# A change to a kernel

A Trainium2 kernel in Tile. Each change is traced through the code before it is run; then its result is given, and at the end why.

## The inputs

From the reference program:

~~~python
D_MODEL = 1024
BATCH = 1
SEQ = 256
DEPTH = 2
MEM_LEN = 256
EPS = 1e-6
D_FF = 2816
CONV_WIDTH = 3
CONV_CH = D_MODEL // 2
SWA_HEADS = 8
SWA_KV_HEADS = 2
SWA_HEAD_DIM = 64
WINDOW = 128
MOBA_HEADS = 8
MOBA_KV_HEADS = 4
MOBA_HEAD_DIM = D_MODEL // MOBA_HEADS
MOBA_BLOCK = 256
MOBA_TOPK = 3
MOBA_Q_CHUNK = 16
REL_BUCKETS = 32
REL_MAX_DIST = 128
REL_HEADS = SWA_HEADS
XA_HEADS = 4
XA_HEAD_DIM = 128
XA_W = XA_HEADS * XA_HEAD_DIM
N_EVEN = (DEPTH + 1) // 2
N_ODD = DEPTH // 2
SWA_Q_W = SWA_HEADS * SWA_HEAD_DIM
SWA_KV_W = SWA_KV_HEADS * SWA_HEAD_DIM
EVEN_IN = 3 * CONV_CH + SWA_Q_W + 2 * SWA_KV_W
EVEN_MIX = CONV_CH + SWA_Q_W
MOBA_Q_W = MOBA_HEADS * MOBA_HEAD_DIM
MOBA_KV_W = MOBA_KV_HEADS * MOBA_HEAD_DIM
ODD_IN = MOBA_Q_W + 2 * MOBA_KV_W
kernel_name = 'hybrid_shortconv_swa_moba_macaron'
_drawn_inputs = setup_inputs
def setup_inputs(seed: int = 0) -> dict:
    key = jax.random.key(seed)
    ks = jax.random.split(key, 32)
    f32 = jnp.float32
    def w(k, shape, fan_in):
        return jax.random.normal(k, shape, f32) * fan_in ** -0.5
    def gain(k, shape):
        return 1.0 + 0.02 * jax.random.normal(k, shape, f32)
    return {
        'x': jax.random.normal(ks[0], (BATCH, SEQ, D_MODEL), f32),
        'mem': jax.random.normal(ks[1], (BATCH, MEM_LEN, D_MODEL), f32),
        'ffn1_norm': gain(ks[2], (DEPTH, D_MODEL)),
        'ffn1_w_gate': w(ks[3], (DEPTH, D_MODEL, D_FF), D_MODEL),
        'ffn1_w_up': w(ks[4], (DEPTH, D_MODEL, D_FF), D_MODEL),
        'ffn1_w_down': w(ks[5], (DEPTH, D_FF, D_MODEL), D_FF),
        'mix_norm': gain(ks[6], (DEPTH, D_MODEL)),
        'ev_w_in': w(ks[7], (N_EVEN, D_MODEL, EVEN_IN), D_MODEL),
        'ev_conv_w': w(ks[8], (N_EVEN, CONV_WIDTH, CONV_CH), CONV_WIDTH),
        'ev_sinks': 0.5 * jax.random.normal(ks[9], (N_EVEN, SWA_HEADS), f32),
        'ev_w_out': w(ks[10], (N_EVEN, EVEN_MIX, D_MODEL), EVEN_MIX),
        'od_w_in': w(ks[11], (N_ODD, D_MODEL, ODD_IN), D_MODEL),
        'od_w_out': w(ks[12], (N_ODD, MOBA_Q_W, D_MODEL), MOBA_Q_W),
        'rel_bias': 0.2 * jax.random.normal(ks[13], (REL_BUCKETS, REL_HEADS), f32),
        'xa_norm': gain(ks[14], (DEPTH, D_MODEL)),
        'xa_w_q': w(ks[15], (DEPTH, D_MODEL, XA_W), D_MODEL),
        'xa_w_kv': w(ks[16], (DEPTH, D_MODEL, 2 * XA_W), D_MODEL),
        'xa_w_o': w(ks[17], (DEPTH, XA_W, D_MODEL), XA_W),
        'mem_norm': gain(ks[18], (D_MODEL,)),
        'ffn2_norm': gain(ks[19], (DEPTH, D_MODEL)),
        'ffn2_w_gate': w(ks[20], (DEPTH, D_MODEL, D_FF), D_MODEL),
        'ffn2_w_up': w(ks[21], (DEPTH, D_MODEL, D_FF), D_MODEL),
        'ffn2_w_down': w(ks[22], (DEPTH, D_FF, D_MODEL), D_FF),
        'final_norm': gain(ks[23], (D_MODEL,)),
    }
def setup_inputs(seed=0):
    import zlib
    import numpy as np
    out = dict(_drawn_inputs(seed))
    spreads = {}
    factors = {'ffn1_norm': 4.157,
     'ev_sinks': 5.402,
     'xa_norm': 8.0,
     'mem_norm': 8.0,
     'ffn2_norm': 6.158,
     'final_norm': 2.901}
    for name, (base, spread) in spreads.items():
        noise = np.random.default_rng([zlib.crc32(name.encode()), seed]).standard_normal(out[name].shape)
        drawn = base * np.exp(spread * noise) if base else spread * noise
        out[name] = __import__('jax').numpy.asarray(drawn.astype(out[name].dtype))
    for name, factor in factors.items():
        out[name] = (out[name] * factor).astype(out[name].dtype)
    return out
~~~

## The kernel

This version passes the check below.

~~~python
import heapq
import math
from collections import deque
from contextlib import ExitStack
from itertools import chain
import numpy as np
import concourse.bacc as bacc
import concourse.bass as bass
import concourse.tile as tile
from concourse import mybir
from concourse.bass_utils import run_bass_kernel_spmd
from concourse.masks import make_identity
F32 = mybir.dt.float32
F32R = mybir.dt.float32r
AF = mybir.ActivationFunctionType
ALU = mybir.AluOpType
AX = mybir.AxisListType
PSUM = bass.MemoryType.PSUM
DRAM = bass.MemoryType.DRAM
P = 128
D = 1024
KT = D // P
S = 256
FF = 2816
FT = FF // P
DEPTH = 2
EPS = 1e-6
NEG = -1e30
BUCKETS = 32
MAX_DIST = 128
WINDOW = 128
XA, EARLY_XA, EARLY_OD = 3, 3, 5
WARM = 9
BLK = 8
CHUNK = 16
NTILES = 4 * (2 * KT * FT + FT * KT) + KT * 18 + KT * KT + KT * 16 + KT * KT + 2 * (KT * 12 + 4 * KT)
NORMS = ["ffn1_norm", "mix_norm", "xa_norm", "ffn2_norm"]
VCOL = {(n, l): (i * DEPTH + l) * KT for i, n in enumerate(NORMS) for l in range(DEPTH)}
VCOL["mem_norm"] = len(NORMS) * DEPTH * KT
VCOL["conv"] = VCOL["mem_norm"] + KT
NVEC = VCOL["conv"] + 3 * 4
class Stream:
    AHEAD_BLOCKS = 4
    AHEAD_CHUNKS = 3
    BUFS = 5
    def __init__(self, nc, pool, src):
        self.nc, self.pool, self.src = nc, pool, src
        self.order = []
        self.raw, self.split = {}, {}
        self.n_loaded = self.n_split = 0
        self.due = deque()
        self.n_due = 0
        self.fine = False
    def load(self, cuts=(0, CHUNK)):
        c = self.n_loaded
        t = self.raw[c] = self.pool.tile([P, CHUNK * P], F32, name="raw", bufs=4)
        self.n_loaded += 1
        for i, j in zip(cuts, cuts[1:]):
            self.nc.sync.dma_start(t[:, i * P:j * P], self.src[c][:, i * P:j * P])
            yield
    def _load_to(self, n):
        while self.n_loaded < min(n, NTILES // CHUNK):
            for _ in self.load():
                pass
    def _due_to(self, n):
        while self.n_due < min(n, NTILES // BLK):
            self.due.append(self.n_due)
            self.n_due += 1
    def fill(self, cuts=None):
        if not self.due:
            return
        cuts = cuts or ((0, BLK // 2, BLK) if self.fine else (0, BLK))
        b = self.due.popleft()
        c, o = divmod(b * BLK, CHUNK)
        self._load_to(c + 1)
        raw = self.raw[c][:, o * P:(o + BLK) * P]
        hi = self.pool.tile([P, BLK * P], F32R, name="whi", bufs=self.BUFS)
        lo = self.pool.tile([P, BLK * P], F32R, name="wlo", bufs=self.BUFS)
        for i, j in zip(cuts, cuts[1:]):
            at = slice(i * P, j * P)
            self.nc.scalar.activation(hi[:, at], raw[:, at], AF.Copy)
            self.nc.vector.tensor_tensor(lo[:, at], raw[:, at], hi[:, at].bitcast(F32), op=ALU.subtract)
        self.split[b] = (hi, lo)
        self.split.pop(b - self.BUFS, None)
        self.n_split = b + 1
    def flush(self):
        while self.due:
            self.fill()
    def take(self, name, layer, row, col, n=1):
        i = len(self.order)
        for k in range(n):
            self.order.append((name, layer, row, col + k * P, 1) if n == 1 else
                              (name, layer, row, col + k % 2 * 2 * P + k // 2, 2))
        b, o = divmod(i, BLK)
        assert o + n <= BLK and n in (1, 4)
        self._load_to(b * BLK // CHUNK + 1 + self.AHEAD_CHUNKS)
        self._due_to(b + 1 + self.AHEAD_BLOCKS)
        while self.n_split <= b:
            self.fill()
        hi, lo = self.split[b]
        return hi[:, o * P:(o + n) * P], lo[:, o * P:(o + n) * P]
class Order:
    def __init__(self):
        self.t = 0.0
        self.tasks = []
        self.n = 0
    def after(self, delay, fn, cost):
        heapq.heappush(self.tasks, (self.t + delay, self.n, fn, cost))
        self.n += 1
    def run(self, fillers):
        fillers = deque(fillers)
        while self.tasks or fillers:
            if self.tasks and self.tasks[0][0] <= self.t:
                self._task()
                continue
            ready = fillers[0][0]() if fillers else math.inf
            if ready <= self.t or (fillers and not self.tasks):
                _, fn, cost = fillers.popleft()
                self.t = max(self.t, ready if ready < math.inf else self.t)
                self.t += cost
                fn()
            elif self.tasks and self.tasks[0][0] <= ready:
                self.t = self.tasks[0][0]
                self._task()
            else:
                self.t = ready
    def _task(self):
        _, _, fn, cost = heapq.heappop(self.tasks)
        self.t += cost
        fn()
def always():
    return 0.0
def paired(t):
    return t.rearrange("p (b a) -> p a b", b=2)
def halves(t):
    return t.rearrange("p (b a) -> p b a", b=2)
def unpaired(ps):
    return ps.rearrange("p (a b) -> p b a", b=2)
class Split:
    def __init__(self, t):
        v = t.rearrange("p (b m a) -> p b m a", b=2, m=2)
        self.v, self.hi, self.lo = v, v[:, :, 0], v[:, :, 1]
        self.both = paired(t)
        self.high, self.low = self.both[:, :P], self.both[:, P:]
def build(nc, tc, ctx, a):
    consts = ctx.enter_context(tc.tile_pool(name="consts", bufs=1))
    wpool = ctx.enter_context(tc.tile_pool(name="wpool", bufs=1))
    act = ctx.enter_context(tc.tile_pool(name="act", bufs=1))
    psum = ctx.enter_context(tc.tile_pool(name="psum", bufs=1, space=PSUM))
    dram = ctx.enter_context(tc.tile_pool(name="dram", bufs=1, space=DRAM))
    def acc_tile():
        return psum.tile([P, 512], F32, name="acc", bufs=4)
    def sc_tile():
        return psum.tile([P, 512], F32, name="sc", bufs=2)
    def tr_tile():
        return psum.tile([P, 512], F32, name="tr", bufs=2)
    def w1():
        return act.tile([P, S], F32, name="w1", bufs=8)
    def w2():
        return act.tile([P, 512], F32, name="w2", bufs=6)
    x = consts.tile([P, KT, S], F32, name="x")
    vecs = consts.tile([P, NVEC], F32, name="vecs")
    ws = Stream(nc, wpool, a["w"])
    nc.scalar.dma_start(vecs, a["vecs"])
    pieces = chain(ws.load((0, 3, 9, CHUNK)), ws.load((0, 8, CHUNK)))
    for k, n in ((0, 1), (1, 1), (2, 2), (4, 2), (6, 2)):
        nc.sync.dma_start(x[:, k:k + n], a["xT"][:, k:k + n])
        next(pieces)
    ws._load_to(ws.AHEAD_CHUNKS)
    ident = consts.tile([P, P], F32, name="ident")
    make_identity(nc, ident)
    ones = consts.tile([P, 1], F32, name="ones")
    nc.gpsimd.memset(ones, 1.0)
    mhalf = consts.tile([P, 2], F32, name="mhalf")
    nc.gpsimd.memset(mhalf, -0.5)
    warm = act.tile([P, 2], F32, name="ms", bufs=2)
    nc.scalar.activation(warm, mhalf, AF.Silu)
    pt = tr_tile()
    for _ in range(WARM):
        nc.tensor.matmul(pt[:, :P], ident, ident, start=True, stop=True)
    pe = Order()
    def col(key, k):
        c = VCOL[key] + k
        return vecs[:, c:c + 1]
    class Normed:
        pass
    def new_normed(key, name, n_bufs, keep=False):
        n = Normed()
        n.key = key
        n.x = [None] * KT
        n.name, n.n_bufs = name, n_bufs
        n.acc = None
        n.ready = False
        n.waiting = []
        n.keep = keep
        return n
    def normed_tile(n, k, src):
        g = col(n.key, k)
        n.x[k] = x2 = Split(act.tile([P, 2 * S], F32R, name=n.name, bufs=n.n_bufs))
        nc.scalar.activation(x2.hi, halves(src), AF.Copy, scale=g)
        nc.vector.scalar_tensor_tensor(x2.lo, halves(src), g, x2.hi.bitcast(F32), op0=ALU.mult, op1=ALU.subtract)
        if not n.ready:
            squares(n, k, src)
    def squares(n, k, src):
        if k == 0:
            n.acc = act.tile([P, S], F32, name="sqacc", bufs=2)
            nc.gpsimd.tensor_tensor(n.acc, src, src, op=ALU.mult)
            return
        sq = act.tile([P, S], F32, name="sq", bufs=2)
        if k < KT - 1:
            nc.gpsimd.tensor_tensor(sq, src, src, op=ALU.mult)
            nc.gpsimd.tensor_tensor(n.acc, n.acc, sq, op=ALU.add)
        else:
            nc.scalar.activation(sq, src, AF.Square)
            nc.vector.tensor_tensor(n.acc, n.acc, sq, op=ALU.add)
    def norm_scale(n, delay=2300):
        def sums():
            pt = tr_tile()
            for t in range(2):
                nc.tensor.matmul(pt[:, t:t + 1], n.acc[:, t * P:(t + 1) * P], ones, start=True, stop=True)
            ms = act.tile([P, 2], F32, name="ms", bufs=2)
            nc.vector.tensor_scalar(ms, pt[:, :2], 1.0 / D, EPS, op0=ALU.mult, op1=ALU.add)
            n.rcol = act.tile([P, 2], F32, name="rcolm" if n.keep else "rcol", bufs=1 if n.keep else 2)
            nc.gpsimd.tensor_tensor(n.rcol, ms, mhalf, op=ALU.pow)
            pe.after(1700, spread, 120)
        def spread():
            pt = tr_tile()
            for t in range(2):
                nc.tensor.transpose(pt[:, t * P:(t + 1) * P], n.rcol[:, t:t + 1].to_broadcast([P, P]), ident)
            n.rbc = act.tile([P, S], F32, name="rbcm" if n.keep else "rbc", bufs=1 if n.keep else 2)
            nc.scalar.activation(n.rbc, pt[:, :S], AF.Copy)
            n.ready = True
            ws.fine = False
            for fn in n.waiting:
                fn()
            n.waiting = []
        pe.after(delay, sums, 250)
    def when_scaled(n, fn):
        if n.ready:
            fn()
        else:
            n.waiting.append(fn)
    def mm(ps, w, x2, start, stop):
        nc.tensor.matmul(ps, w[0], x2.both, start=start, stop=False)
        nc.tensor.matmul(ps[:, :S], w[1], x2.high, start=False, stop=stop)
    def mm_narrow(ps, w, x2, start, stop):
        nc.tensor.matmul(ps[:, :S], w[0], x2.high, start=start, stop=False)
        nc.tensor.matmul(ps[:, :S], w[0], x2.low, start=False, stop=False)
        nc.tensor.matmul(ps[:, :S], w[1], x2.high, start=False, stop=stop)
    def join(out, ps):
        nc.scalar.activation(halves(out), unpaired(ps[:, S:]), AF.Copy)
        nc.vector.tensor_tensor(halves(out), unpaired(ps[:, :S]), halves(out), op=ALU.add)
        return out
    def group(name, layer, c, n, evac):
        cell = []
        def part(ks):
            def go():
                if ks[0] == 0:
                    cell.append(acc_tile())
                ps = cell[0]
                for k in ks:
                    mm_narrow(ps, ws.take(name, layer, k * P, c), n.x[k], k == 0, k == KT - 1)
                if ks[-1] == KT - 1:
                    src = unpaired(ps[:, :S])
                    if not n.ready:
                        src = halves(w1())
                        nc.scalar.activation(src, unpaired(ps[:, :S]), AF.Copy)
                    when_scaled(n, lambda: evac(src))
            return always, go, len(ks) * 327
        return [part(range(4)), part(range(4, 8))]
    def group_tok(name, layer, c, n, evac):
        ps = []
        def part(ks):
            def go():
                if ks[0] == 0:
                    ps.extend(acc_tile() for _ in range(2))
                for k in ks:
                    wh, wl = (paired(w) for w in ws.take(name, layer, k * P, c, 4))
                    for t in range(2):
                        xh, xl = (n.x[k].v[:, t, h] for h in range(2))
                        nc.tensor.matmul(ps[t], xh, wh, start=k == 0, stop=False)
                        nc.tensor.matmul(ps[t], xh, wl, start=False, stop=False)
                        nc.tensor.matmul(ps[t], xl, wh, start=False, stop=k == KT - 1)
                if ks[-1] == KT - 1:
                    when_scaled(n, lambda: evac(ps))
            return always, go, len(ks) * 1300
        return [part(range(k, k + 2)) for k in range(0, KT, 2)]
    def add_to_x(j, part, nxt):
        nc.vector.tensor_tensor(halves(x[:, j]), part, halves(x[:, j]), op=ALU.add)
        normed_tile(nxt, j, x[:, j])
    def split_tile(src):
        x2 = Split(act.tile([P, 2 * S], F32R, name="h", bufs=FT))
        nc.scalar.activation(x2.hi, halves(src), AF.Copy)
        nc.vector.tensor_tensor(x2.lo, halves(src), x2.hi.bitcast(F32), op=ALU.subtract)
        return x2
    def to_tokens(out):
        def go():
            for u in range(2):
                for c in range(2):
                    pt = tr_tile()
                    for k in range(4):
                        nc.tensor.transpose(pt[:, k * P:(k + 1) * P], x[:, 4 * c + k, u * P:(u + 1) * P], ident)
                    nc.scalar.activation(out[:, u, c * 512:(c + 1) * 512], pt, AF.Copy)
        return go
    def ffn(which, layer, n, nxt, first=False, last=False):
        h = [None] * FT
        cur = {}
        def gates():
            for f in range(3):
                cur[f, 0] = acc_tile()
            for k in range(KT):
                for f in range(3):
                    w = ws.take(f"{which}_w_gate", layer, k * P, f * P)
                    mm(cur[f, 0], w, n.x[k], k == 0, k == KT - 1)
            for f in range(3):
                cur[f, 0] = join(w1(), cur[f, 0])
        def gate_up(f, part, ks):
            def go():
                if ks[0] == 0:
                    cur[f, part] = acc_tile()
                ps = cur[f, part]
                w = f"{which}_w_{'up' if part else 'gate'}"
                for k in ks:
                    mm(ps, ws.take(w, layer, k * P, f * P), n.x[k], k == 0, k == KT - 1)
                if ks[-1] == KT - 1:
                    cur[f, part] = join(w1(), ps)
                    if part == 1:
                        when_scaled(n, lambda: evac(f, cur[f, 0], cur[f, 1]))
            return always, go, len(ks) * 327
        def evac(f, g, u):
            nc.vector.tensor_tensor(g, g, n.rbc, op=ALU.mult)
            nc.scalar.activation(g, g, AF.Silu)
            ws.fill()
            nc.vector.tensor_tensor(u, g, u, op=ALU.mult)
            ws.fill()
            h[f] = split_tile(u)
            ws.flush()
        def down(j):
            def go():
                ps = acc_tile()
                ws.fine = j == KT - 1
                for k in range(FT):
                    w = ws.take(f"{which}_w_down", layer, k * P, j * P)
                    (mm_narrow if ws.fine else mm)(ps, w, h[k], k == 0, k == FT - 1)
                t = w1()
                part = unpaired(ps[:, :S]) if ws.fine else halves(join(t, ps))
                nc.vector.scalar_tensor_tensor(halves(t), part, 0.5, halves(n.rbc), op0=ALU.mult, op1=ALU.mult)
                add_to_x(j, halves(t), nxt)
                ws.flush()
            return always, go, FT * 327
        def down_tok():
            late = 2 * (ws.BUFS - 1)
            half_r = act.tile([P, 2], F32, name="half_r", bufs=1)
            pe.after(30000, lambda: nc.vector.tensor_scalar(half_r, n.rcol, 0.5, None, op0=ALU.mult), 0)
            pss, got, mean = {}, {}, [EPS, EPS]
            def part(fs, *regions):
                c = regions[0][1] // 512
                def go():
                    for f in fs:
                        if (f, c) not in got:
                            got[f, c] = ws.take(f"{which}_w_down", layer, f * P, c * 512, 4)
                        for reg in regions:
                            u, c0, c1 = reg
                            if f == 0:
                                pss[reg] = (sc_tile if c == 1 and c1 - c0 == 512 else acc_tile)()[:, :c1 - c0]
                            ps = pss[reg]
                            wh, wl = (paired(w)[:, (c0 - c * 512) // 2:(c1 - c * 512) // 2] for w in got[f, c])
                            hh, hl = (h[f].v[:, u, m] for m in range(2))
                            nc.tensor.matmul(ps, hh, wh, start=f == 0, stop=False)
                            nc.tensor.matmul(ps, hh, wl, start=False, stop=False)
                            nc.tensor.matmul(ps, hl, wh, start=False, stop=f == FT - 1)
                    if fs[-1] == FT - 1:
                        for u, c0, c1 in regions:
                            evac_tok(u, slice(c0, c1), pss[u, c0, c1])
                return always, go, sum(len(fs) * (c1 - c0) * 654 // 512 for _, c0, c1 in regions)
            def evac_tok(u, at, ps):
                y = xtok[:, u, at]
                nc.vector.scalar_tensor_tensor(y, ps, half_r[:, u:u + 1], y, op0=ALU.mult, op1=ALU.add)
                ss = act.tile([P, 1], F32, name="ss", bufs=2)
                nc.scalar.activation(w2()[:, :at.stop - at.start], y, AF.Square, accum_out=ss)
                ms = act.tile([P, 1], F32, name="mean", bufs=4)
                nc.vector.tensor_scalar(ms, ss, 1.0 / D, mean[u], op0=ALU.mult, op1=ALU.add)
                mean[u] = ms
                if at.stop < D:
                    nc.gpsimd.tensor_tensor(y, y, gfin[:, at], op=ALU.mult)
                    return
                r = act.tile([P, 1], F32, name="rcol", bufs=2)
                nc.gpsimd.tensor_tensor(r, ms, mhalf[:, 0:1], op=ALU.pow)
                out = a["out"][u * P:(u + 1) * P]
                nc.scalar.activation(xtok[:, u, :512], xtok[:, u, :512], AF.Copy, scale=r)
                nc.scalar.dma_start(out[:, :512], xtok[:, u, :512])
                nc.vector.scalar_tensor_tensor(y, y, r, gfin[:, at], op0=ALU.mult, op1=ALU.mult)
                if at.start > 512:
                    y = xtok[:, u, 512:at.start]
                    nc.vector.tensor_scalar(y, y, r, None, op0=ALU.mult)
                nc.sync.dma_start(out[:, 512:], xtok[:, u, 512:])
            end = range(FT - late, FT)
            right = ((0, 512, D), (1, 512, 768), (1, 768, D))
            return [part(range(i, i + 2), (0, 0, 512), (1, 0, 512)) for i in range(0, FT, 2)] + [
                part(range(FT - late), *right)] + [part(end, reg) for reg in right]
        norm_scale(n)
        parts = (range(4), range(4, KT))
        ups = [(always, gates, 3 * KT * 327)] if first else []
        ups += [gate_up(f, part, ks) for f in range(FT) for part in range(2) for ks in parts
                if not (first and part == 0 and f < 3)]
        if last:
            xtok = act.tile([P, 2, D], F32, name="bias", bufs=1)
            gfin = act.tile([P, D], F32, name="kT", bufs=2)
            src = a["final_norm"]
            nc.sync.dma_start(gfin, bass.AP(tensor=src.tensor, offset=src.offset, ap=[[0, P], [1, D]]))
            pe.after(20000, to_tokens(xtok), 2000)
        pe.run(ups + (down_tok() if last else [down(j) for j in range(KT)]))
    def softmax(ps, spans, bias, sink):
        pr = w2()
        m = act.tile([P, 2], F32, name="m", bufs=4)
        neg = act.tile([P, 2], F32, name="neg", bufs=4)
        den = act.tile([P, 2], F32, name="den", bufs=4)
        inv = act.tile([P, 2], F32, name="inv", bufs=4)
        if bias is None:
            nc.vector.tensor_reduce(neg, ps.rearrange("p (t k) -> p t k", t=2), axis=AX.X, op=ALU.max, negate=True)
            src = ps
        else:
            for t, (a0, a1) in enumerate(spans):
                nc.vector.tensor_tensor_reduce(pr[:, a0:a1], ps[:, a0:a1], bias[:, 0 if t else P:], 1.0,
                                               NEG if sink is None else sink, ALU.add, ALU.max, m[:, t:t + 1])
            nc.vector.tensor_scalar(neg, m, -1.0, None, op0=ALU.mult)
            src = pr
        for t, (a0, a1) in enumerate(spans):
            nc.scalar.activation(pr[:, a0:a1], src[:, a0:a1], AF.Exp, bias=neg[:, t:t + 1], accum_out=den[:, t:t + 1])
        if sink is not None:
            es = act.tile([P, 2], F32, name="es", bufs=4)
            nc.scalar.activation(es, neg, AF.Exp, bias=sink)
            ws.fill()
            nc.vector.tensor_tensor(den, den, es, op=ALU.add)
        else:
            ws.fill()
        nc.vector.reciprocal(inv, den)
        for t, (a0, a1) in enumerate(spans):
            nc.vector.tensor_scalar(pr[:, a0:a1], pr[:, a0:a1], inv[:, t:t + 1], None, op0=ALU.mult)
        return pr
    CAUSAL = ((0, P), (P, 3 * P))
    FULL = ((0, S), (S, 2 * S))
    def scores(q, k, causal):
        ps = sc_tile()
        if causal:
            nc.tensor.matmul(ps[:, :P], q[:, :P], k[:, :P], start=True, stop=True)
            nc.tensor.matmul(ps[:, P:3 * P], q[:, P:], k, start=True, stop=True)
        else:
            for t in range(2):
                nc.tensor.matmul(ps[:, t * S:(t + 1) * S], q[:, t * P:(t + 1) * P], k, start=True, stop=True)
        return ps
    def turn(pr, causal):
        pt = tr_tile()
        blocks = ((0, 0), (1, 1), (2, 2)) if causal else ((0, 0), (1, 2), (2, 1), (3, 3))
        for to, at in blocks:
            nc.tensor.transpose(pt[:, to * P:(to + 1) * P], pr[:, at * P:(at + 1) * P], ident)
        n = len(blocks) * P
        out = w2()
        nc.scalar.activation(out[:, :n], pt[:, :n], AF.Copy)
        return out
    def weigh(out, v, pT, causal):
        nc.tensor.matmul(out, v(0), pT[:, :S], start=True, stop=False)
        if causal:
            nc.tensor.matmul(out[:, P:], v(1), pT[:, S:3 * P], start=False, stop=True)
        else:
            nc.tensor.matmul(out, v(1), pT[:, S:], start=False, stop=True)
    def attend(heads, done, causal, values=always):
        n = len(heads)
        state = {}
        def go_scores():
            pss = [scores(q, k, causal) for q, k, *_ in heads]
            state["p"] = [softmax(ps if not causal else ps[:, :3 * P], CAUSAL if causal else FULL, b, s)
                          for ps, (_, _, _, b, s, _) in zip(pss, heads)]
            pe.after(2600 + 1500 * n, go_turn, 250 * n)
        def go_turn():
            state["pT"] = [turn(p, causal) for p in state["p"]]
            pe.after(700 + 300 * n, go_weigh, 700 * n)
        def go_weigh():
            if values() == math.inf:
                pe.after(1500, go_weigh, 0)
                return
            out = tr_tile()[:, :S]
            for pT, (_, _, v, _, _, (r0, r1)) in zip(state["pT"], heads):
                weigh(out[r0:r1], v, pT, causal)
            done(split_tile(out))
            ws.flush()
        pe.after(900, go_scores, 660 * n if causal else 900 * n)
    def out_proj(name, layer, o, nxt, early):
        n_k = len(o)
        fillers = []
        for js, cut in ((range(0, 4), early), (range(4, 8), n_k)):
            ps = {}
            for part in (range(0, cut), range(cut, n_k)):
                if not part:
                    continue
                for j in js:
                    def ready(part=part):
                        got = [o[k] for k in part]
                        return math.inf if any(g is None for g in got) else max(g[1] for g in got)
                    def go(j=j, part=part, ps=ps):
                        if part[0] == 0:
                            ps[j] = acc_tile()
                        for k in part:
                            mm_narrow(ps[j], ws.take(name, layer, k * P, j * P), o[k][0], k == 0, k == n_k - 1)
                        if part[-1] == n_k - 1:
                            add_to_x(j, unpaired(ps[j][:, :S]), nxt)
                            ws.flush()
                    fillers.append((ready, go, len(part) * 327))
        return fillers
    line = dram.tile([2, 8, 384], F32, name="line")
    dists = dram.tile([2, P, 8, 384], F32, name="dists")
    def make_bias():
        tab = consts.tile([BUCKETS + 1, 8], F32, name="tab")
        nc.gpsimd.dma_start(tab[:BUCKETS], a["rel_bias"])
        nc.gpsimd.memset(tab[BUCKETS:BUCKETS + 1], NEG)
        sinks = consts.tile([P, 8], F32, name="sinks")
        nc.gpsimd.dma_start(sinks, bass.AP(tensor=a["ev_sinks"].tensor, offset=a["ev_sinks"].offset, ap=[[0, P], [1, 8]]))
        oh = act.tile([BUCKETS + 1, 768], F32, name="bias", bufs=1)
        nc.gpsimd.dma_start(oh, a["onehot"])
        by = act.tile([8, 768], F32, name="kT", bufs=2)
        for h in range(2):
            pt = tr_tile()
            nc.tensor.matmul(pt[:8, :384], tab, oh[:, h * 384:(h + 1) * 384], start=True, stop=True)
            nc.vector.tensor_copy(by[:, h * 384:(h + 1) * 384], pt[:8, :384])
        nc.gpsimd.dma_start(line.rearrange("w h i -> h w i"), by.rearrange("h (w i) -> h w i", w=2))
        for i in range(2):
            nc.gpsimd.dma_start(dists[i], bass.AP(tensor=line.tensor, offset=line.offset + i * 8 * 384,
                                                  ap=[[0, P], [1, 8 * 384]]).rearrange("p (h i) -> p h i", h=8))
        return sinks
    def load_bias(which):
        t = act.tile([P, 8, 256], F32, name="bias", bufs=1)
        nc.gpsimd.dma_start(t, bass.AP(tensor=dists.tensor, offset=dists.offset + which * P * 8 * 384 + 127,
                                       ap=[[8 * 384 - 1, P], [384, 8], [1, 256]]))
        return t
    def k_groups(name, layer, c, n, kT, n_heads):
        def evac(h):
            return lambda t: nc.vector.tensor_tensor(halves(kT[:, h]), t, halves(n.rbc), op=ALU.mult)
        return [f for h in range(n_heads) for f in group(name, layer, c + h * P, n, evac(h))]
    made = set()
    def v_group(name, layer, c, n, v):
        def evac(pss):
            for t, ps in enumerate(pss):
                nc.scalar.activation(v[:, t], ps, AF.Copy, scale=n.rcol[:, t:t + 1])
            made.add(id(v))
        return group_tok(name, layer, c, n, evac)
    def kv_tiles():
        return (act.tile([P, 4, S], F32, name="kT", bufs=2), act.tile([P, 2, 512], F32, name="v", bufs=2))
    def collector(o, i):
        def done(t):
            o[i] = (t, pe.t + 900)
        return done
    def even_mixer(n, nxt, bias, sinks, extra):
        kT = act.tile([P, S], F32, name="kev", bufs=1)
        v = act.tile([P, 2, P], F32, name="vev", bufs=1)
        o = [None] * 8
        def evac_k(t):
            nc.vector.tensor_tensor(halves(kT), t, halves(n.rbc), op=ALU.mult)
        def evac_v(t):
            vT = w1()
            nc.vector.tensor_tensor(halves(vT), t, halves(n.rbc), op=ALU.mult)
            def go():
                pt = tr_tile()
                for i in range(2):
                    nc.tensor.transpose(pt[:, i * P:(i + 1) * P], vT[:, i * P:(i + 1) * P], ident)
                nc.scalar.activation(v.rearrange("p t d -> p (t d)"), pt[:, :S], AF.Copy)
            pe.after(800, go, 150)
        def evac_q(i):
            def fn(t):
                q = act.tile([P, S], F32, name="q", bufs=3)
                nc.vector.scalar_tensor_tensor(halves(q), t, 64 ** -0.5, halves(n.rbc), op0=ALU.mult, op1=ALU.mult)
                heads = []
                for s in range(2):
                    r = (64 * s, 64 * s + 64)
                    h = i + 4 * s
                    heads.append((q[r[0]:r[1]], kT[r[0]:r[1]], lambda t, r=r: v[:, t, r[0]:r[1]], bias[:, h],
                                  sinks[:, h:h + 1], r))
                attend(heads, collector(o, 4 + i), True)
            return fn
        conv = {}
        def evac_c(c):
            def fn(t):
                conv[c] = act.tile([P, S], F32, name="cg", bufs=2)
                nc.vector.tensor_tensor(halves(conv[c]), t, halves(n.rbc), op=ALU.mult)
            return fn
        def evac_u(c):
            def fn(t):
                u = w1()
                nc.vector.tensor_tensor(halves(u), t, halves(n.rbc), op=ALU.mult)
                cv = act.tile([P, S + 2], F32, name="cv", bufs=2)
                nc.gpsimd.memset(cv[:, :2], 0.0)
                nc.gpsimd.tensor_tensor(cv[:, 2:], u, conv[c], op=ALU.mult)
                conv[c] = cv
            return fn
        def evac_b(c):
            def fn(t):
                cv = conv[c]
                taps = [col("conv", j * 4 + c) for j in range(3)]
                b = w1()
                nc.vector.tensor_tensor(halves(b), t, halves(n.rbc), op=ALU.mult)
                y = w1()
                nc.vector.tensor_scalar(y, cv[:, :S], taps[0], None, op0=ALU.mult)
                nc.vector.scalar_tensor_tensor(y, cv[:, 1:S + 1], taps[1], y, op0=ALU.mult, op1=ALU.add)
                nc.vector.scalar_tensor_tensor(y, cv[:, 2:S + 2], taps[2], y, op0=ALU.mult, op1=ALU.add)
                nc.vector.tensor_tensor(y, y, b, op=ALU.mult)
                collector(o, c)(split_tile(y))
                ws.flush()
            return fn
        W = "ev_w_in"
        f = group(W, 0, 2048, n, evac_k) + group(W, 0, 2176, n, evac_v)
        for i in range(4):
            f += group(W, 0, 1536 + i * P, n, evac_q(i))
        for c in range(4):
            f += group(W, 0, 512 + c * P, n, evac_c(c)) + group(W, 0, 1024 + c * P, n, evac_u(c))
            f += group(W, 0, c * P, n, evac_b(c))
        norm_scale(n)
        pe.run(f + extra + out_proj("ev_w_out", 0, o, nxt, 8))
    def odd_mixer(n, nxt, bias, extra):
        kT, v = kv_tiles()
        o = [None] * 8
        def evac_q(h):
            def fn(t):
                q = act.tile([P, S], F32, name="q", bufs=3)
                nc.vector.scalar_tensor_tensor(halves(q), t, 128 ** -0.5, halves(n.rbc), op0=ALU.mult, op1=ALU.mult)
                c = h // 2
                attend([(q, kT[:, c], lambda t: v[:, t, c * P:(c + 1) * P], bias[:, h], None, (0, P))],
                       collector(o, h), True)
            return fn
        W = "od_w_in"
        f = k_groups(W, 0, 1024, n, kT, 4) + v_group(W, 0, 1536, n, v)
        for h in range(8):
            f += group(W, 0, h * P, n, evac_q(h))
        norm_scale(n)
        pe.run(f + extra + out_proj("od_w_out", 0, o, nxt, EARLY_OD))
    def memory(layer, n, nxt, kT, v, extra):
        o = [None] * 4
        def evac_q(h):
            def fn(t):
                q = act.tile([P, S], F32, name="q", bufs=3)
                nc.vector.scalar_tensor_tensor(halves(q), t, 128 ** -0.5, halves(n.rbc), op0=ALU.mult, op1=ALU.mult)
                attend([(q, kT[:, h], lambda t: v[:, t, h * P:(h + 1) * P], None, None, (0, P))],
                       collector(o, h), False, lambda: 0.0 if id(v) in made else math.inf)
            return fn
        norm_scale(n)
        f = [group("xa_w_q", layer, h * P, n, evac_q(h)) for h in range(4)]
        f[XA:XA] = [extra]
        pe.run(list(chain(*f)) + out_proj("xa_w_o", layer, o, nxt, EARLY_XA))
    xn = lambda key: new_normed(key, "x", KT)
    n = xn(("ffn1_norm", 0))
    ws._due_to(ws.AHEAD_BLOCKS)
    for k in range(KT):
        normed_tile(n, k, x[:, k])
        if k % 2 == 0:
            ws.fill(((0, 3, 6, BLK), (0, 1, 4, BLK), (0, BLK), (0, BLK))[k // 2])
    nxt = xn(("mix_norm", 0))
    early = {}
    def biases():
        early["sinks"] = make_bias()
        early["bias"] = load_bias(0)
    mn = new_normed("mem_norm", "h", FT, keep=True)
    def load_mem():
        mem = wpool.tile([P, KT, S], F32, name="raw", bufs=4)
        nc.sync.dma_start(mem, a["memT"])
        return mem
    def mem_scale():
        mem = load_mem()
        for k in range(KT):
            squares(mn, k, mem[:, k])
        norm_scale(mn, 30000)
    pe.after(30000, biases, 0)
    pe.after(60000, mem_scale, 0)
    ffn("ffn1", 0, n, nxt, first=True)
    bias, sinks = early["bias"], early["sinks"]
    kv = {}
    def mem_keys(layer):
        kv[layer] = kv_tiles()
        pe.after(9000, lambda: [normed_tile(mn, k, m[:, k]) for m in [load_mem()] for k in range(KT)], 0)
        return k_groups("xa_w_kv", layer, 0, mn, kv[layer][0], 4)
    def mem_values(layer):
        return v_group("xa_w_kv", layer, 512, mn, kv[layer][1])
    n, nxt = nxt, xn(("xa_norm", 0))
    even_mixer(n, nxt, bias, sinks, mem_keys(0))
    bias = load_bias(1)
    n, nxt = nxt, xn(("ffn2_norm", 0))
    memory(0, n, nxt, *kv[0], mem_values(0))
    n, nxt = nxt, xn(("ffn1_norm", 1))
    ffn("ffn2", 0, n, nxt)
    n, nxt = nxt, xn(("mix_norm", 1))
    ffn("ffn1", 1, n, nxt)
    n, nxt = nxt, xn(("xa_norm", 1))
    odd_mixer(n, nxt, bias, mem_keys(1))
    n, nxt = nxt, xn(("ffn2_norm", 1))
    memory(1, n, nxt, *kv[1], mem_values(1))
    ffn("ffn2", 1, nxt, None, last=True)
    assert len(ws.order) == NTILES, (len(ws.order), NTILES)
    return ws.order
def onehot():
    dist = 255 - np.arange(384)
    n = np.maximum(dist, 0)
    exact = BUCKETS // 2
    nf = np.maximum(n, 1).astype(np.float32)
    large = exact + (np.log(nf / np.float32(exact)) / np.float32(math.log(MAX_DIST / exact))
                     * np.float32(BUCKETS - exact)).astype(np.int32)
    bucket = np.where(n < exact, n, np.minimum(large, BUCKETS - 1))
    rows = np.zeros((BUCKETS + 1, 2, 384), np.float32)
    for w, ok in enumerate(((dist >= 0) & (dist < WINDOW), dist >= 0)):
        row = np.where(ok, bucket, BUCKETS)
        rows[row, w, np.arange(384)] = 1.0
    return rows.reshape(BUCKETS + 1, 768)
def tokens_last(m):
    return np.ascontiguousarray(m.reshape(S, KT, P).transpose(2, 1, 0))
def kernel(**inputs):
    inp = {k: np.asarray(v) for k, v in inputs.items()}
    nc = bacc.Bacc("TRN2", target_bir_lowering=False, num_devices=1)
    shapes = {"w": (NTILES // CHUNK, P, CHUNK * P), "xT": (P, KT, S), "memT": (P, KT, S), "vecs": (P, NVEC), "final_norm": (1, D),
              "rel_bias": (BUCKETS, 8), "ev_sinks": (1, 8), "onehot": (BUCKETS + 1, 768)}
    a = {k: nc.dram_tensor(f"in_{k}", s, F32, kind="ExternalInput").ap() for k, s in shapes.items()}
    a["out"] = nc.dram_tensor("out", (S, D), F32, kind="ExternalOutput").ap()
    with tile.TileContext(nc, schedule_with_timeline_sim=True) as tc, ExitStack() as ctx:
        order = build(nc, tc, ctx, a)
    heads = np.concatenate([np.r_[i * 64:i * 64 + 64, (i + 4) * 64:(i + 4) * 64 + 64] for i in range(4)])
    cols = np.r_[0:1536, 1536 + heads, 2048:2304]
    rows = np.r_[0:512, 512 + heads]
    w = {k: inp[k] for k in inp if "_w_" in k}
    w["ev_w_in"] = inp["ev_w_in"][:, :, cols]
    w["ev_w_out"] = inp["ev_w_out"][:, rows]
    stream = np.empty((NTILES // CHUNK, P, CHUNK, P), inp["x"].dtype)
    for i, (name, layer, r, c, step) in enumerate(order):
        stream[i // CHUNK, :, i % CHUNK] = w[name][layer, r:r + P, c:c + P * step:step]
    vecs = [inp[n][l].reshape(KT, P) for n in NORMS for l in range(DEPTH)]
    vecs += [inp["mem_norm"].reshape(KT, P)]
    vecs += [inp["ev_conv_w"][0].reshape(12, P)]
    arrays = {
        "w": stream.reshape(shapes["w"]),
        "xT": tokens_last(inp["x"][0]),
        "memT": tokens_last(inp["mem"][0]),
        "vecs": np.ascontiguousarray(np.concatenate(vecs).T),
        "final_norm": inp["final_norm"].reshape(1, D),
        "rel_bias": np.ascontiguousarray(inp["rel_bias"]),
        "ev_sinks": np.ascontiguousarray(inp["ev_sinks"]),
        "onehot": onehot(),
    }
    r = run_bass_kernel_spmd(nc, [{f"in_{k}": v for k, v in arrays.items()}], core_ids=[0])
    return r.results[0]["out"].reshape(1, S, D)
~~~

## The check

Each version is built for the chip and then run in the instruction-level simulator with its race detector on. The run must end, and the outputs must be finite and agree with the reference within bounds. A version can fail by a data race, a semaphore race, a deadlock, NaN or inf, wrong values, a read of memory that it has not written, or a refusal by the build. The simulator fills memory that was never written with NaN and refuses most reads of bytes that still belong to an earlier tile. Tile gives a tile its slot at its first write; tiles of one tag take their slots in the order in which the code first writes them, while other ready work may be reordered; a deadlock over slots is found when the kernel is built. The race detector takes semaphore waits and drains, with what follows from them, as order. Queue order serves between TensorE's matmuls and transposes, except in the row-tile case below; on another engine it does not order a compute instruction's write after an earlier compute instruction's read, whatever the distance. It also counts as data races, when nothing orders them, two engines on one PSUM bank and 32-partition quadrant, reads included; two matmuls from different row tiles of one tiling mode into one bank and quadrant; and two Pool instructions in which different Q7 cores both read or both write the same 16 partitions, the cores being counted from each operand's start partition. A wait on an engine's compute instruction covers its earlier compute instructions. Most reads of SBUF or PSUM bytes last written under another tensor's name are refused, padding included.

## Change 1, to the kernel above

~~~diff
--- before.py
+++ after.py
@@ -421,7 +421,7 @@
             src = ps
         else:
             for t, (a0, a1) in enumerate(spans):
-                nc.vector.tensor_tensor_reduce(pr[:, a0:a1], ps[:, a0:a1], bias[:, 0 if t else P:], 1.0,
+                nc.vector.tensor_tensor_reduce(pr[:, a0:a1], ps[t], bias[:, 0 if t else P:], 1.0,
                                                NEG if sink is None else sink, ALU.add, ALU.max, m[:, t:t + 1])
             nc.vector.tensor_scalar(neg, m, -1.0, None, op0=ALU.mult)
             src = pr
@@ -469,7 +469,7 @@
         state = {}
         def go_scores():
             pss = [scores(q, k, causal) for q, k, *_ in heads]
-            state["p"] = [softmax(ps if not causal else ps[:, :3 * P], CAUSAL if causal else FULL, b, s)
+            state["p"] = [softmax([ps[:, a0:a1] for a0, a1 in CAUSAL] if causal else ps, CAUSAL if causal else FULL, b, s)
                           for ps, (_, _, _, b, s, _) in zip(pss, heads)]
             pe.after(2600 + 1500 * n, go_turn, 250 * n)
         def go_turn():
@@ -485,6 +485,55 @@
             done(split_tile(out))
             ws.flush()
         pe.after(900, go_scores, 660 * n if causal else 900 * n)
+    def attend_two(q, k2, v2, biases, sinks, done):
+        state = {}
+        def go_scores():
+            q2 = Split(act.tile([P, 2 * S], F32R, name="q2", bufs=2))
+            nc.scalar.activation(q2.hi, halves(q), AF.Copy)
+            nc.vector.tensor_tensor(q2.lo, halves(q), q2.hi.bitcast(F32), op=ALU.subtract)
+            both = [sc_tile(), sc_tile()]
+            for t in range(2):
+                ps = both[t][:, :(t + 1) * S]
+                kh, kl = (paired(k)[:, :(t + 1) * P] for k in k2)
+                qh, ql = (q2.v[:, t, m] for m in range(2))
+                nc.tensor.matmul(ps, qh, kh, start=True, stop=False)
+                nc.tensor.matmul(ps, qh, kl, start=False, stop=False)
+                nc.tensor.matmul(ps, ql, kh, start=False, stop=True)
+            state["p"] = [softmax([ps[:, :(t + 1) * S].rearrange("p (k s) -> p s k", s=2)[:, s] for t, ps in enumerate(both)],
+                                  CAUSAL, biases[s], sinks[s]) for s in range(2)]
+            pe.after(5600, go_turn, 700)
+        def go_turn():
+            first, last = tr_tile(), tr_tile()
+            for s, pr in enumerate(state["p"]):
+                for to, at in ((0, 0), (1, 1)):
+                    nc.tensor.transpose(first[:, s * S + to * P:s * S + (to + 1) * P], pr[:, at * P:(at + 1) * P], ident)
+            for s, pr in enumerate(state["p"]):
+                nc.tensor.transpose(last[:, s * P:(s + 1) * P], pr[:, 2 * P:3 * P], ident)
+            hi, lo, end = (act.tile([P, 512], F32R, name="w2", bufs=6) for _ in range(3))
+            nc.scalar.activation(hi, first, AF.Copy)
+            nc.vector.tensor_tensor(lo, first, hi.bitcast(F32), op=ALU.subtract)
+            end = Split(end)
+            nc.scalar.activation(end.hi, halves(last[:, :S]), AF.Copy)
+            nc.vector.tensor_tensor(end.lo, halves(last[:, :S]), end.hi.bitcast(F32), op=ALU.subtract)
+            state["pT"] = (paired(hi), paired(lo)), (end.high, end.low)
+            pe.after(1600, go_weigh, 1000)
+        def go_weigh():
+            out = tr_tile()
+            for t, (ph, pl) in enumerate(state["pT"]):
+                ps = out if t == 0 else out[:, S:]
+                vh, vl = v2(t)
+                nc.tensor.matmul(ps, vh, ph, start=t == 0, stop=False)
+                nc.tensor.matmul(ps, vh, pl, start=False, stop=False)
+                nc.tensor.matmul(ps, vl, ph, start=False, stop=t == 1)
+            x2 = Split(act.tile([P, 2 * S], F32R, name="h", bufs=FT))
+            for s in range(2):
+                r = slice(64 * s, 64 * s + 64)
+                src = halves(out.rearrange("p (q s) -> p s q", s=2)[r, s])
+                nc.scalar.activation(x2.hi[r], src, AF.Copy)
+                nc.vector.tensor_tensor(x2.lo[r], src, x2.hi[r].bitcast(F32), op=ALU.subtract)
+            done(x2)
+            ws.flush()
+        pe.after(1400, go_scores, 1000)
     def out_proj(name, layer, o, nxt, early):
         n_k = len(o)
         fillers = []
@@ -549,12 +598,23 @@
         def done(t):
             o[i] = (t, pe.t + 900)
         return done
-    def even_mixer(n, nxt, bias, sinks, extra):
-        kT = act.tile([P, S], F32, name="kev", bufs=1)
-        v = act.tile([P, 2, P], F32, name="vev", bufs=1)
+    def kv2_tiles():
+        k = act.tile([P, 4 * S], F32R, name="kT", bufs=2)
+        for s in range(4):
+            r = slice(64 * (1 - s % 2), 64 * (1 - s % 2) + 64)
+            nc.gpsimd.memset(k[r, s * S:(s + 1) * S].bitcast(F32), 0.0)
+        v = act.tile([P, 2 * S], F32R, name="v", bufs=2)
+        return (k[:, :2 * S], k[:, 2 * S:]), (v[:, :S], v[:, S:])
+    def even_mixer(n, nxt, bias, sinks, kv2, extra):
+        k2, v2 = kv2
         o = [None] * 8
         def evac_k(t):
+            kT = w1()
             nc.vector.tensor_tensor(halves(kT), t, halves(n.rbc), op=ALU.mult)
+            for s in range(2):
+                r, at = slice(64 * s, 64 * s + 64), slice(s * S, (s + 1) * S)
+                nc.scalar.activation(k2[0][r, at], kT[r], AF.Copy)
+                nc.vector.tensor_tensor(k2[1][r, at], kT[r], k2[0][r, at].bitcast(F32), op=ALU.subtract)
         def evac_v(t):
             vT = w1()
             nc.vector.tensor_tensor(halves(vT), t, halves(n.rbc), op=ALU.mult)
@@ -562,19 +622,15 @@
                 pt = tr_tile()
                 for i in range(2):
                     nc.tensor.transpose(pt[:, i * P:(i + 1) * P], vT[:, i * P:(i + 1) * P], ident)
-                nc.scalar.activation(v.rearrange("p t d -> p (t d)"), pt[:, :S], AF.Copy)
+                nc.scalar.activation(v2[0], pt[:, :S], AF.Copy)
+                nc.vector.tensor_tensor(v2[1], pt[:, :S], v2[0].bitcast(F32), op=ALU.subtract)
             pe.after(800, go, 150)
         def evac_q(i):
             def fn(t):
                 q = act.tile([P, S], F32, name="q", bufs=3)
                 nc.vector.scalar_tensor_tensor(halves(q), t, 64 ** -0.5, halves(n.rbc), op0=ALU.mult, op1=ALU.mult)
-                heads = []
-                for s in range(2):
-                    r = (64 * s, 64 * s + 64)
-                    h = i + 4 * s
-                    heads.append((q[r[0]:r[1]], kT[r[0]:r[1]], lambda t, r=r: v[:, t, r[0]:r[1]], bias[:, h],
-                                  sinks[:, h:h + 1], r))
-                attend(heads, collector(o, 4 + i), True)
+                attend_two(q, k2, lambda t: [v[:, t * P:(t + 1) * P] for v in v2], [bias[:, i], bias[:, i + 4]],
+                           [sinks[:, h:h + 1] for h in (i, i + 4)], collector(o, 4 + i))
             return fn
         conv = {}
         def evac_c(c):
@@ -678,7 +734,7 @@
     def mem_values(layer):
         return v_group("xa_w_kv", layer, 512, mn, kv[layer][1])
     n, nxt = nxt, xn(("xa_norm", 0))
-    even_mixer(n, nxt, bias, sinks, mem_keys(0))
+    even_mixer(n, nxt, bias, sinks, kv2_tiles(), mem_keys(0))
     bias = load_bias(1)
     n, nxt = nxt, xn(("ffn2_norm", 0))
     memory(0, n, nxt, *kv[0], mem_values(0))
~~~

### Trace

1. The hunks in order.
 - `softmax` reads `ps[t]` instead of a span of `ps`.
 - `attend` passes a list of `CAUSAL` slices.
 - `attend_two` is new. It uses tag `q2` (2 bufs of 2 KiB), two `sc` tiles, two `tr` tiles in `go_turn`, one in `go_weigh`, three `w2` tiles in F32R, and one `h`.
 - `kv2_tiles` takes `kT` and `v` slots, with Pool memsets.
 - `even_mixer` drops `kev` and `vev`, splits K and V, and calls `attend_two`.
 - The call site passes `kv2_tiles()`.

2. Does SBUF still hold? Bytes per partition:
 - consts: 8192+352+512+4·32 = 9184.
 - wpool: 32768+20480+20480 = 73728.
 - act: w1 8192, w2 12288, x 16384, h 45056, sqacc/sq/rbc 6144, rbcm 1024, bias/kT/v 24576, q 3072, q2 4096, cg 2048, cv 2112, small tags about 1024. This gives 126016.

 The sum is 208928 against 212992 (208 KiB, the usable size the Trainium skill's SBUF page gives as approximate). About 4 KB remains, so it fits.

3. Is every K byte written before the scores read it? `kv2_tiles` zeros rows 64–127 of columns 0–255 and 512–767, and rows 0–63 of columns 256–511 and 768–1023. `evac_k` with s=0 writes rows 0–63 of 0–255 (hi) and 512–767 (lo); s=1 writes rows 64–127 of the others. The two sets tile the whole [128,1024]. The zeros make one 128-row contraction give each head its own 64 rows. Covered.

4. Do the layouts agree? `paired(k)[:, :(t+1)*P]` yields column 2·key+s, and the softmax view `"p (k s) -> p s k"` undoes it. Spans are 128 for t=0 and 256 for t=1, matching (0,128) and (128,384). In `go_turn`, `first` column s·256+to·128+q is read by `paired(hi)` as column 2q+s over 256 queries. `end.high` takes 128 queries by two heads into `out[:, S:]`. Key block 1 only reaches query tile 1, as causality requires. The final split reads rows 64s..64s+63 of head s. The values are consistent.

5. PSUM accumulation in `go_weigh`: `start=t == 0` covers all 512 columns, so the t=1 matmuls add onto set bits in columns 256–511. In `go_scores` the two groups sit in separate banks. Operands are F32R on both sides with fp32 PSUM output, the same form as `group_tok`. Nothing illegal shows.

6. Tags `kT` and `v`: `by`, then k2, then layer 0's kT, layer 1's, then `gfin`, over two slots. Layer 1's tile waits for k2's readers, which finish within the even mixer. No cycle there.

7. Tag `w2` has six slots, and each pair now wants two `pr` plus three in `go_turn`. In what order does `Order` emit them? With t=0 at `norm_scale` and 1308 per group part:
 - k parts end at 2616; `sums` leads to 2866; v parts end at 5482; `spread` leads to 5602.
 - q0 first part 6910, the V transpose task 7060, q0 done 8368. scores0 is due at 9768.
 - q1 first part 9676, then the zero-cost memory load; q1 done 10984, scores1 due 12384.
 - scores0 runs to 11984; turn0 is due at 17584.
 - q2 first part 13292; scores1 to 14292, turn1 due 19892; q2 done 15600, scores2 due 17000.
 - q3 first part 16908, q3 done 18216, scores3 due 19616.
 - scores2 (17000) pops before turn0 (17584) and ends at 19216. turn0 ends at 19916, weigh0 due 21516. scores3 ends at 20916, then turn1.

 The code order of `w2` first writes is therefore pr0a, pr0b, pr1a, pr1b, pr2a, pr2b, hi0, lo0, end0, pr3a, pr3b, hi1, and so on.

8. The six `pr` tiles fill all six slots before turn0. The transposes of turn0 read pr0a and pr0b into `first0` and `last0`, the two `tr` slots. That releases two `w2` slots, taken by hi0 and lo0. Where does end0 get a slot?
 - From hi0 or lo0: they are read only in weigh0, whose `out` is a `tr` tile behind first1 and last1.
 - From pr1a or pr1b: each is read by turn1 both into `first1` and, through `nc.tensor.transpose(last[:, s * P:(s + 1) * P], pr[:, 2 * P:3 * P], ident)`, into `last1`.
 - From pr2: read in turn2, later still.

9. Can last1 be written? Once hi0 and lo0 have read first0, its `tr` slot goes to first1. The other slot holds last0, whose only readers are the writes of `end.hi` and `end.lo`. Hence last1 waits for last0's release, last0 waits for end0, end0 waits for a pr1 release, and pr1 waits for the transposes into last1. This is a closed cycle.

10. Could reordering open it? Tiles of one tag are first written in code order, so neither out0 before last1 nor hi1 before end0 is possible. No other tile holds a `w2` slot in this phase; the remaining users are in later phases. The old `turn` needed one `tr` and one `w2` per head: two released `pr` slots served two outputs. The new third tile is what exceeds them.

11. Other places, briefly. `sc` needs two tiles per pair, freed by the reductions into `pr`; scores3 waits on pr2's reductions, which run. `q` with three buffers is freed by the `q2` split. In `attend`, memory passes the whole `ps` with `bias is None`, which still takes the reduce branch.

12. Weighing: arithmetic, coverage and space hold. The slot cycle between `w2` and `tr` follows from the emitted order, not from timing on the chip, so the build should find it on every schedule. The forecast is a deadlock over slots at turn0 of the even mixer.

Verdict before the run: it deadlocks (chance of passing: 6 in 100).

### Result

The version deadlocked.

~~~text
DeadlockException: Deadlock detected!
Tile bias_3439 (needed by I-3440, InstDMACopy from kernel.py::581) is waiting for a slot of tag 'bias' (without tag= or offset=, a tile's tag is its name) of pool 'act' (bufs=1); all of that tag's slots are held by bias_520.
Tile tr_2500 (needed by I-2505, InstMatmult from kernel.py::511) is waiting for a slot of tag 'tr' (without tag= or offset=, a tile's tag is its name) of pool 'psum' (bufs=2); all of that tag's slots are held by tr_2442, tr_2499.
Tile w2_2451 (needed by I-2454, InstActivation from kernel.py::516) is waiting for a slot of tag 'w2' (without tag= or offset=, a tile's tag is its name) of pool 'act' (bufs=6); all of that tag's slots are held by w2_2309, w2_2329, w2_2401, w2_2421, w2_2449, w2_2450.
Tile raw_3366 (needed by I-3367, InstDMACopy from kernel.py::59) is waiting for a slot of tag 'raw' (without tag= or offset=, a tile's tag is its name) of pool 'wpool' (bufs=4); all of that tag's slots are held by raw_3075, raw_3129, raw_3218, raw_3292.
Tile whi_3213 (needed by I-3215, InstActivation from kernel.py::81) is waiting for a slot of tag 'whi' (without tag= or offset=, a tile's tag is its name) of pool 'wpool' (bufs=5); all of that tag's slots are held by whi_3131, whi_3165, whi_3169, whi_3173, whi_3177.
If the tiles on a line above must be live at the same time, raise bufs= for their tag or give some of them another tag.
  line 774, in kernel: with tile.TileContext(nc, schedule_with_timeline_sim=True) as tc, ExitStack() as ctx:
~~~

## Trying a fix

Steps 7 to 9 found this cycle: w2_2451 is `end0`, behind six held `w2` slots (four `pr`, `hi0`, `lo0`); tr_2500 is `last1`, behind tr_2442 (`last0`) and tr_2499 (`first1`). Moving `end` to `h` breaks it; the even mixer needs 20 of its 22 slots.

~~~diff
--- before.py
+++ after.py
@@ -510,8 +510,8 @@
             for s, pr in enumerate(state["p"]):
                 nc.tensor.transpose(last[:, s * P:(s + 1) * P], pr[:, 2 * P:3 * P], ident)
-            hi, lo, end = (act.tile([P, 512], F32R, name="w2", bufs=6) for _ in range(3))
+            hi, lo = (act.tile([P, 512], F32R, name="w2", bufs=6) for _ in range(2))
             nc.scalar.activation(hi, first, AF.Copy)
             nc.vector.tensor_tensor(lo, first, hi.bitcast(F32), op=ALU.subtract)
-            end = Split(end)
+            end = Split(act.tile([P, 2 * S], F32R, name="h", bufs=FT))
             nc.scalar.activation(end.hi, halves(last[:, :S]), AF.Copy)
             nc.vector.tensor_tensor(end.lo, halves(last[:, :S]), end.hi.bitcast(F32), op=ALU.subtract)
~~~

`end0` frees `last0`, so turn1 frees pair 1's `pr` slots for pair 3. `end1` frees `last1` for `out0`; weigh0 then frees `hi0` and `lo0` for pair 1. Tag `h` holds at most eight memory tiles, eight outputs and four ends, with no extra space. The remaining risk is a second fault behind the deadlock, such as the F32 memset of F32R keys; passing looks likelier. Chance of passing: 79 in 100.

The patched version passed the check.

The build went through and the outputs agreed with the reference; the patched version was not run on a chip. The patch cures the fault: `end` no longer asks tag `w2` for a third slot, and both turns may still be pending at once. All of the change is kept. It spends spare `h` slots: by the code's count 20 of 22, leaving two. No printed line shows another such place.

## Why change 1 failed

The check's rule decides: a tile gets its slot at its first write, in code order within a tag; and it keeps it until its last access, for the tiles here its last reader. So, with the `pr` tiles of pairs 1 and 2 holding four of the six `w2` slots, `first, last = tr_tile(), tr_tile()` and the three `w2` outputs form a wait that no schedule opens. Before the change, `turn` wrote one `tr` tile and one `w2` tile for each `pr` it read, so outputs never outnumbered the slots released.

On a chip. The build stops while the instructions are being ordered, so no program exists and nothing reaches a chip.

The trace in hindsight. The forecast was right. Steps 7 to 9 decided it. In step 8 one clause is false: it says that hi0 and lo0 are read only in weigh0, but `nc.vector.tensor_tensor(lo, first, hi.bitcast(F32), op=ALU.subtract)` in `go_turn` also reads hi0. Its last reader is still in weigh0, so the slot is not freed sooner and the cycle stands. Step 6's list is also wrong: `odd_mixer` takes a pair of its own by `kv_tiles()`, first written between the pairs of `mem_keys(0)` and `mem_keys(1)`, so the pair that follows layer 0's is that one; `by` and `gfin` have tag `kT` only. This does not bear on the cycle. The space sum recounts to 208928, which the patched version leaves as it was. The deadlock left step 4's values and step 5's accumulation untested in the failing version. The patched version changes only the tag of `end` there, and it agreed with the reference.

To carry over. When a change makes one stage take more tiles of a tag than it releases, write out the first writes of that tag in emitted order, with every pending pair counted, and follow each waiting tile through the other tags (here `tr`) that its readers need.
